# A change to a kernel

A Trainium2 kernel in raw Bass. Each change is traced through the code before it is run; then its result is given, and at the end why.

## The inputs

From the reference program:

~~~python
D_MODEL = 1024
BATCH = 1
SEQ = 256
DEPTH = 2
POOL_WINDOWS = (2, 4, 8, 16)
N_POOL_GROUPS = len(POOL_WINDOWS)
POOL_WIDTH = D_MODEL // 2
POOL_GROUP = POOL_WIDTH // N_POOL_GROUPS
RET_HEADS = 4
RET_QK_DIM = 64
RET_V_DIM = 128
RET_WIDTH = RET_HEADS * RET_V_DIM
RET_CHUNK = 128
ROPE_BASE = 10000.0
AB_SPLITS = (POOL_WIDTH,
             POOL_WIDTH + RET_HEADS * RET_QK_DIM,
             POOL_WIDTH + 2 * RET_HEADS * RET_QK_DIM,
             POOL_WIDTH + 2 * RET_HEADS * RET_QK_DIM + RET_WIDTH)
AB_IN = POOL_WIDTH + 2 * RET_HEADS * RET_QK_DIM + 2 * RET_WIDTH
AB_OUT_IN = POOL_WIDTH + RET_WIDTH
HGRN_HEADS = 8
HGRN_EXPAND = 128
HGRN_FDIM = HGRN_HEADS * HGRN_EXPAND
HGRN_V_DIM = D_MODEL // HGRN_HEADS
HGRN_CHUNK = 32
C_SPLITS = (HGRN_FDIM, 2 * HGRN_FDIM, 2 * HGRN_FDIM + D_MODEL)
C_IN = 2 * HGRN_FDIM + 2 * D_MODEL
PEER_HEADS = 8
PEER_NKEYS = 128
PEER_EXPERTS = PEER_NKEYS * PEER_NKEYS
PEER_KEY_DIM = 256
PEER_HALF = PEER_KEY_DIM // 2
def setup_inputs(seed=0):
    out = dict(first_inputs(seed))
    for name, value in second_inputs(seed + 1).items():
        if name != "x":
            out[name + "_2"] = value
    return out
def setup_inputs(seed=0):
    import zlib
    import numpy as np
    out = dict(_drawn_inputs(seed))
    spreads = {}
    factors = {'pool_scale': 3.306, 'ret_norm_g': 3.698, 'hgrn_norm_g': 4.118}
    for name, (base, spread) in spreads.items():
        noise = np.random.default_rng([zlib.crc32(name.encode()), seed]).standard_normal(out[name].shape)
        drawn = base * np.exp(spread * noise) if base else spread * noise
        out[name] = jnp.asarray(drawn.astype(out[name].dtype))
    for name, factor in factors.items():
        out[name] = (out[name] * factor).astype(out[name].dtype)
    return out
~~~

## The kernel

This version passes the check below. Parts that the changes do not touch are left out, as marked.

~~~python
from contextlib import ExitStack
import numpy as np
import concourse.bass as bass
from concourse import mybir
F32 = mybir.dt.float32
F32R = mybir.dt.float32r
BF16 = mybir.dt.bfloat16
U32 = mybir.dt.uint32
ALU = mybir.AluOpType
ACT = mybir.ActivationFunctionType
AX = mybir.AxisListType.X
P = 128
D = 1024
DC = D // P
T = 256
# ... lines 16 to 18 left out
SLOTS = 3
NEG = -3.0e38
HEADS = 8
# ... lines 22 to 39 left out
CCH = 32
# ... lines 41 to 83 left out
class Kernel:
    def __init__(self, nc, ctx, dram, out, stages):
        self.nc, self.d, self.out = nc, dram, out
        self.stages = stages
        self.first, self.kind, self.cols_before, self.rows_before = {}, [], [0], [0]
# ... lines 89 to 99 left out
        def sb(name, shape, dt=F32):
            return ctx.enter_context(nc.sbuf_tensor(name, shape, dt))
        def ps(name, shape):
            return ctx.enter_context(nc.psum_tensor(name, shape, F32))
        self.sem_names = []
        def sem(name):
            self.sem_names.append(name)
            return ctx.enter_context(nc.semaphore(name))
# ... lines 108 to 124 left out
        self.gate = self.gate_all[:, :, :, :, :]
# ... lines 126 to 130 left out
        self.col = [ps(f"col{i}", [P, 512]) for i in range(SLOTS)]
        self.misc = ps("misc", [P, 512])
        self.acc = [ps(f"acc{i}", [P, 512]) for i in range(4)]
# ... lines 134 to 136 left out
        self.used = sem("slab_used")
        self.evac = sem("column_evacuated")
# ... lines 139 to 181 left out
    def cols(self, s):
        n = self.cols_before[s.base]
# ... lines 184 to 186 left out
    def rows_in_slot(self, s, more=0):
        n = sum(self.kind[m] == "row" for m in range(s.slot, s.base, SLOTS)) + more
        return n if s.turn is None else s.turn + n
    def rows(self, s, more=0):
# ... lines 191 to 194 left out
    def gates_before(self, layer, late):
        peers = sum(name[:4] == "peer" for name in self.stages[:self.stages.index(f"peer{layer}")])
# ... lines 197 to 199 left out
    def gate_pass(self, layer, late):
        if late:
            return self.col, EARLY, self.gates_before(layer, 1)
# ... lines 203 to 224 left out
def view(t, at, *shape, p=P):
# ... lines 226 to 230 left out
    sizes = dict(zip(names[1:], shape[1:], strict=True))
# ... lines 232 to 243 left out
def sync_program(k, sp):
# ... lines 245 to 251 left out
        first = k.first[name]
# ... lines 253 to 270 left out
    def params(stage):
        if stage == "ab":
            ab = MixAB(k)
            for dst, name in ((ab.cos, "cos"), (ab.sin, "sin"), (ab.count, "pool_count"), (ab.pool_w, "pool_w"),
                              (ab.pool_scale, "pool_scale"), (ab.decay, "ret_decay")):
# ... lines 276 to 278 left out
        elif stage == "peer0":
            norm_param(1, ("ln_g", 1), ("ln_b", 1))
        elif stage == "c":
# ... lines 282 to 287 left out
        elif stage == "peer1":
            norm_param(1, ("ln_g", 3), ("ln_b", 3))
        elif stage == "s":
# ... lines 291 to 322 left out
    for n, stage in enumerate(k.stages):
        if stage[:4] == "peer":
            peer(n)
        else:
            for part in PARTS_OF[stage]:
                stream(f"{stage}_{part}", SLOTS if n == 0 and part == "in" else 0)
# ... lines 329 to 337 left out
def gpsimd_program(k, pool):
# ... lines 339 to 353 left out
    for name in k.stages:
        if name[:4] == "peer":
            peer(int(name[4]))
        else:
            for part in PARTS_OF[name]:
                stage(f"{name}_{part}", k.count[f"{name}_{part}"])
class Tensor:
# ... lines 361 to 369 left out
    def bank_free(self, s):
        k = self.k
        if s.base >= SLOTS and k.cols_before[s.base - SLOTS + 1]:
            self.pe.wait_ge(k.evac, k.cols(s - (SLOTS - 1)))
    def features(self, s, n=T, fresh=False, at=0):
# ... lines 375 to 378 left out
        for c in range(DC):
            if fresh and c % 4 == 0:
                self.w.next(k.x_ready, 2)
            ins = self.split_matmuls(k.col[s.slot][:, 0:n], (hi[:, c, :], lo[:, c, :]),
                                     (k.x_hi[:, c, at:at + n], k.x_lo[:, c, at:at + n]), c == 0, c == DC - 1)
        ins.then_inc(k.used, 1)
    def wide(self, s, c, banks, at=0):
        k = self.k
        self.slab_ready(s)
        for t in range(NT):
            cut = slice(at + t * P, at + (t + 1) * P)
            for half in range(2):
                n = slice(half * 512, (half + 1) * 512)
# ... lines 392 to 394 left out
    def rows(self, s, y_hi, y_lo, start, stop):
        k = self.k
        self.slab_ready(s)
        for t in range(NT):
            for half in range(2):
                cut, n = slice(t * P, (t + 1) * P), slice(half * 512, (half + 1) * 512)
                ins = self.split_matmuls(k.acc[t * 2 + half][:, :], (y_hi[:, cut], y_lo[:, cut]),
                                         (k.w_hi[s.slot][:, n], k.w_lo[s.slot][:, n]), start, stop,
                                         skip_group_check=True)
        ins.then_inc(k.used, 1)
    def transpose_x(self, src, meta, parts):
# ... lines 406 to 414 left out
        if meta is not None:
            self.w.next(k.meta_ready)
            for c in range(DC):
                ins = pe.transpose(k.misc[:, c * META:(c + 1) * META], meta[:, c * P:(c + 1) * P],
                                   k.ident[0:META, 0:META])
            ins.then_inc(k.xt, 1)
    def peer(self, layer):
        k, pe, w = self.k, self.pe, self.w
        first = k.first[f"wq{layer}"]
# ... lines 424 to 428 left out
        pe.wait_ge(k.evac, k.cols_before[first + HP])
# ... lines 430 to 439 left out
        first = k.first[f"u{layer}"]
# ... lines 441 to 445 left out
        for t in range(NT):
            pe.transpose(k.misc[:, t * P:(t + 1) * P], r.i1[t], k.ident[:, :])
            pe.transpose(k.acc[0][:, t * P:(t + 1) * P], r.gate[t], k.ident[:, :])
# ... lines 449 to 452 left out
        def gates(b, late, wait=True):
            banks, _, g0 = k.gate_pass(layer, late)
            pe.wait_ge(k.oh_ready, b.index() + (g0 + 1))
            if late and b.base % 2:
                pe.wait_ge(k.oh1_ready, b.half() + (k.scalar_onehots(layer) + 1))
            if wait:
                pe.wait_ge(k.g_used, b.index() + (g0 + 1 - SLOTS))
            for t in range(GB):
                for n in range(PARTS):
                    ins = pe.matmul(banks[b.slot][:, t * EARLY:(t + 1) * EARLY], k.oh1[:, b.base % 2, t, :],
                                    k.oh2[:, b.base % 2, n, t, :], start=n == 0, stop=n == PARTS - 1)
            ins.then_inc(k.g_full, 1)
        def gate_pass(late, slab):
            for n in range(HEAD):
                slab(n)
                gates(Slab(n), late, wait=n >= SLOTS)
            with pe.Fori(0, TURNS - 1) as i:
                for n in range(HEAD, HEAD + UNROLL):
                    slab(n, i * 2)
                    gates(Slab(n, i * 2), late)
            for n in range(BATCHES - UNROLL, BATCHES - 1):
                slab(n)
                gates(Slab(n), late)
            gates(Slab(BATCHES - 1), late)
# ... lines 477 to 481 left out
        pe.wait_ge(k.evac, k.cols_before[values])
        gate_pass(True, lambda n, i=None: None if n == 0 else self.row_slab(Slab(values + n, i)))
        first = values
# ... lines 485 to 493 left out
    def row_tail(self, end):
        k, pe = self.k, self.pe
        for t in range(NT):
            cut = slice(t * P, (t + 1) * P)
            for s in (Slab(end - SLOTS + n) for n in range(SLOTS)):
# ... lines 499 to 502 left out
                for half in range(2):
                    n = slice(half * 512, (half + 1) * 512)
                    ins = self.split_matmuls(k.acc[t * 2 + half][:, :], (c_hi[:, cut], c_lo[:, cut]),
                                             (k.w_hi[s.slot][:, n], k.w_lo[s.slot][:, n]), False, s.base == end - 1,
                                             skip_group_check=True)
# ... lines 508 to 533 left out
class Scalar:
# ... lines 535 to 546 left out
    def column(self, s, dst, func=ACT.Copy, n=T, src=None):
        k, act = self.k, self.act
        act.wait_ge(k.used, s.index(-1))
        src = k.col[s.slot][:, 0:n] if src is None else src(k.col[s.slot])
        act.activation(dst, src, func).then_inc(k.evac, 1)
# ... lines 552 to 555 left out
    def wide(self, last, parts, sem):
        k, act = self.k, self.act
        act.wait_ge(k.used, last + 1)
        for bank, dst, func in parts:
            act.activation(dst, bank[:, :], func).then_inc(sem, 1)
    def lead_x(self, tiles, meta=False):
# ... lines 562 to 569 left out
        if meta:
            w.next(k.xt)
            act.activation(k.x_hi[:, :, 0:META], k.misc[:, 0:DC * META].rearrange("p (c t) -> p c t", c=DC),
# ... lines 573 to 580 left out
        k, act, rows, cols = self.k, self.act, src.shape[0], src.shape[1]
# ... lines 582 to 589 left out
        for half in range(2):
# ... lines 591 to 596 left out
    def finish(self, name, end):
        k, act = self.k, self.act
        after = k.stages[k.stages.index(name) + 1:][:1]
        act.activation(k.small[:, 46:47], k.small[:, 47:48], ACT.Sqrt)
        if after == ("s",):
            self.w.next(k.meta, 16)
            self.square(MixS(k).meta, 2 * NT)
            self.tile_std(NT)
        self.split_lead(Slab(end))
        if name in RMS_AFTER:
            self.tile_squares(0, bool(after))
        else:
            self.tile_std(0)
        self.split_lead(Slab(end + 1))
        self.split_lead(Slab(end + 2))
        if name in RMS_AFTER:
            self.tile_squares(1, bool(after))
            if after:
                self.lead_x(range(NT))
        elif after != ("s",):
            self.lead_x([0])
            self.tile_std(1)
            self.lead_x([1])
        else:
            self.tile_std(1)
            for t in range(NT):
                self.tile_squares(t, True)
            self.lead_x(range(NT), meta=True)
    def peer(self, layer):
        k, act, w = self.k, self.act, self.w
        first = k.first[f"wq{layer}"]
# ... lines 628 to 636 left out
        first = k.first[f"u{layer}"]
# ... lines 638 to 644 left out
        for t in range(NT):
            w.next(k.m_ready)
            act.activation(r.gate[t], r.gate[t], ACT.Exp).then_inc(k.e_ready, 1)
# ... lines 648 to 650 left out
        act.activation(k.neg_i1[:, :], k.misc[:, 0:T], ACT.Copy, scale=-1.0).then_inc(k.i1_ready, 1)
# ... lines 652 to 705 left out
class Route:
    def __init__(self, k):
        lay = Lay(k, ROUTE)
        self.gate = [lay(SELS) for _ in range(NT)]
        self.i1 = [lay(SELS) for _ in range(NT)]
        self.i2 = [lay(SELS) for _ in range(NT)]
# ... lines 712 to 715 left out
        self.half = lay(HEADS, TOPK).bitcast(U32)
        self.half_b = lay(SELS).bitcast(BF16).rearrange("p (n two) -> p n two", two=2)
        self.sums = [lay(HEADS) for _ in range(NT)]
class Vector:
# ... lines 720 to 722 left out
    def rest_x(self, meta=False):
        k, dve, w = self.k, self.dve, self.w
        at, before = META if meta else 0, w.count(k.xhi)
        for half in range(2):
            for t in range(NT):
                dve.wait_ge(k.xhi, before + (3 if half == 0 and t else 2 * t + half + 1))
                cut = (slice(None), slice(4 * half, 4 * half + 4), slice(at + t * P, at + (t + 1) * P))
# ... lines 730 to 732 left out
        if meta:
            w.next(k.xhi)
            dve.tensor_tensor(k.x_lo[:, :, 0:META], k.misc[:, 0:DC * META].rearrange("p (c t) -> p c t", c=DC),
                              k.x_hi[:, :, 0:META].bitcast(F32), ALU.subtract).then_inc(k.x_ready, 1)
    def add_residual(self, t, last, alpha, ready=None):
# ... lines 738 to 742 left out
        for half in range(2):
            acc = k.acc[t * 2 + half][:, :]
            ins = dve.scalar_tensor_tensor(acc, k.h[:, t, half * 512:(half + 1) * 512], alpha, acc, ALU.mult, ALU.add)
# ... lines 746 to 756 left out
    def layer_norm(self, slot, last, in_psum):
# ... lines 758 to 761 left out
        for t in range(NT):
# ... lines 763 to 768 left out
            dve.tensor_scalar(k.small[:, 4 + t:5 + t], mean_var[:, t, 1:2], LN_EPS, None, ALU.add).then_inc(k.var, 1)
# ... lines 770 to 776 left out
            for half in range(2):
                cut, acc = slice(half * 512, (half + 1) * 512), k.acc[t * 2 + half][:, :]
                ins = dve.scalar_tensor_tensor(acc if in_psum else k.h[:, t, cut], acc, k.small[:, 12 + t:13 + t],
                                               bias[:, cut], ALU.mult, ALU.add)
                if not in_psum:
                    ins.then_inc(k.h_part, 1)
                elif half:
# ... lines 784 to 790 left out
    def mean_square(self, t, slot, first):
        k, dve, own = self.k, self.dve, self.own
        sums = k.small[:, 40 + 2 * t:41 + 2 * t]
        if t < NT:
            self.w.next(k.sq, 2)
            own.do(dve.tensor_tensor(sums, sums, k.small[:, 41 + 2 * t:42 + 2 * t], ALU.add))
# ... lines 797 to 799 left out
        dve.tensor_scalar(k.small[:, 4 + t:5 + t], sums, 1.0 / D, RMS_EPS, ALU.mult, ALU.add).then_inc(k.var, 1)
# ... lines 801 to 803 left out
    def rms_norm(self, t, slot, saved):
        k, dve = self.k, self.dve
        self.mean_square(t, slot, NT if slot == 2 else 0)
        for half in range(2):
            cut = slice(half * 512, (half + 1) * 512)
# ... lines 809 to 848 left out
    def route(self, t):
# ... lines 850 to 857 left out
        own.do(dve.tensor_tensor(cand.rearrange("p h (a b) -> p h a b", a=TOPK),
                                 halves[:, :, 0, :].unsqueeze(3).to_broadcast(shape),
                                 halves[:, :, 1, :].unsqueeze(2).to_broadcast(shape), ALU.add))
        own.join()
        best = r.gate[t].rearrange("p (h k) -> p h k", h=HEADS)
# ... lines 863 to 870 left out
        for half, dst in enumerate((r.i1[t], r.i2[t])):
# ... lines 872 to 885 left out
            own.do(dve.tensor_reduce(dst, pick, AX, ALU.add))
            own.join()
    def peer(self, layer):
# ... lines 889 to 893 left out
        for t in range(NT):
            w.next(k.e_ready)
            gate = r.gate[t].rearrange("p (h k) -> p h k", h=HEADS)
            own.do(dve.tensor_reduce(r.sums[t], gate, AX, ALU.add))
# ... lines 898 to 900 left out
            dve.tensor_tensor(gate, gate, r.sums[t].unsqueeze(2).to_broadcast([P, HEADS, TOPK]), ALU.mult)\
# ... lines 902 to 908 left out
        for n in range(PARTS):
            own.do(dve.tensor_copy(k.gate[:, :, n, :, :], rest.unsqueeze(3).to_broadcast([P, BATCHES, GB, 2])))
            own.join()
            if n + 1 < PARTS:
                own.do(dve.tensor_tensor(left, rest, k.gate[:, :, n, :, 0], ALU.subtract))
# ... lines 914 to 916 left out
        def onehots(b, late, wait=True):
            _, at, g0 = k.gate_pass(layer, late)
# ... lines 919 to 936 left out
            dve.tensor_tensor(k.oh2[:, slot, :, :, :].rearrange("p n t (i two) -> p n t i two", two=2),
                              mask.unsqueeze(1).to_broadcast(shape),
                              k.gate[:, bass.ds(b.index(), 1), :, :, :].rearrange("p b n t two -> p (b n) t two")
# ... lines 940 to 947 left out
        def gate_pass(step):
            for n in range(HEAD):
                step(n)
            with dve.Fori(0, TURNS - 1) as i:
                for n in range(HEAD, HEAD + UNROLL):
                    step(n, i * 2)
            for n in range(BATCHES - UNROLL, BATCHES):
                step(n)
        for n in range(2):
            onehots(Slab(n), 0, wait=k.gates_before(layer, 0) + n > 0)
        dve.wait_ge(k.evac, k.cols_before[k.first[f"u{layer}"] + EARLY])
        late_u = k.first[f"u{layer}"] + EARLY
        first = k.first[f"v{layer}"]
        def early(n, i=None):
# ... lines 962 to 964 left out
            elif n + 2 == BATCHES:
# ... lines 966 to 974 left out
        dve.wait_ge(k.evac, k.cols_before[first])
# ... lines 976 to 1024 left out
def scalar_program(k, act):
# ... lines 1026 to 1030 left out
    for name in k.stages:
# ... lines 1032 to 1039 left out
        e.finish(name, end)
class MixAB:
# ... lines 1042 to 1045 left out
    def __init__(self, k):
        self.k = k
        self.out = [k.col[0], k.col[2]]
        self.yT = [k.misc, k.col[1]]
# ... lines 1050 to 1054 left out
        self.decay = lay(RH, 3 * P)
        self.gain = lay(RH * P)
        self.u = lay(POOLG, self.PAD + T)
        self.win = [lay(POOLG, self.PAD + T) for _ in range(2)]
        self.pooled = lay(POOLG, T)
        self.x = [lay(2, T) for _ in range(2)]
        self.prod = [lay(2, T) for _ in range(4)]
        self.rot = [lay(2, T) for _ in range(2)]
# ... lines 1063 to 1070 left out
    def tensor(self, e):
        k, pe, w = self.k, e.pe, e.w
        m = k.m
        first = k.first["ab_in"]
        for n in range(8):
            e.features(Slab(first + n), fresh=n == 0)
        pe.wait_ge(k.evac, k.cols_before[first + 8])
        wide = [*k.col, k.misc]
# ... lines 1079 to 1090 left out
        for h in range(RH):
            rows = slice(h * self.HALF, (h + 1) * self.HALF)
            for src, to, out in ((0, slice(0, T), slice(0, T)), (1, slice(P, T), slice(T, T + P))):
# ... lines 1094 to 1101 left out
        for h in range(RH):
            w.next(m["ret_probs"])
            cut = slice(h * P, (h + 1) * P)
# ... lines 1105 to 1118 left out
    def scalar(self, e):
        k, act, w = self.k, e.act, e.w
        first = k.first["ab_in"]
# ... lines 1122 to 1126 left out
        e.wide(first + 8 + DC - 1, [(k.col[0], self.v[:, 0, :], ACT.Copy), (k.col[2], self.v[:, 1, :], ACT.Copy),
                                    (k.col[1], self.g[:, 0, :], ACT.Silu), (k.misc, self.g[:, 1, :], ACT.Silu)],
# ... lines 1129 to 1137 left out
    def vector(self, e):
        k, dve, w, own = self.k, e.dve, e.w, e.own
        m = k.m
        first = k.first["ab_in"]
# ... lines 1142 to 1144 left out
        dve.wait_ge(k.evac, first + POOLG)
        end = self.PAD + T
        for j in range(POOLG):
            for g in range(j, POOLG):
                at = self.PAD - (2 ** (g + 1) - 2 ** (j + 1))
                src = self.u if j == 0 else self.win[(j - 1) % 2]
                own.do(dve.tensor_tensor(self.win[j % 2][:, g, at:end], src[:, g, at:end],
                                         src[:, g, at - 2 ** j:end - 2 ** j], ALU.add))
# ... lines 1153 to 1158 left out
        dve.wait_ge(k.evac, first + 8)
        for n, (half, table) in enumerate(((0, self.cos), (1, self.sin), (1, self.cos), (0, self.sin))):
# ... lines 1161 to 1164 left out
        dve.tensor_tensor(self.rot[1], self.prod[2], self.prod[3], ALU.add).then_inc(m["rope_ready"], 1)
# ... lines 1166 to 1171 left out
        for h in range(RH):
            w.next(m["ret_scores"])
            dve.tensor_tensor(self.probs[:, h, :], k.acc[h][:, 0:3 * P], self.decay[:, h, :], ALU.mult)\
# ... lines 1175 to 1189 left out
        dve.tensor_scalar(self.var, self.mean_var[:, :, 1], LN_EPS, None, ALU.add).then_inc(k.var, 1)
# ... lines 1191 to 1195 left out
                n = t * RH + h
                own.do(dve.tensor_scalar(self.o[:, t, h * P:(h + 1) * P], self.out[t][:, h * P:(h + 1) * P],
                                         self.mean_var[:, n, 0:1], self.inv[:, n:n + 1], ALU.subtract, ALU.mult))
        own.join()
        dve.tensor_tensor(self.o, self.o, self.g, ALU.mult).then_inc(m["ret_y"], 1)
        for n in range(self.OUT_AHEAD, 8):
            if n >= 4 and n % 2 == 0:
                w.next(m["y_ready"])
# ... lines 1204 to 1209 stand in the diff
        self.banks = [*k.col, k.misc]
        lay = Lay(k, MIX)
        self.bound = lay(2, CH)
        self.restart = lay(T)
        self.causal = lay(P).bitcast(U32)
        self.gain = lay(CH)
        self.f = lay(CH, T)
        self.q = lay(CH, T)
# ... lines 1218 to 1223 left out
        self.ktok = lay(NT, CH, P)
        self.state = [lay(CH, P) for _ in range(3)]
        for spent in (self.b, self.f):
            room = spent.rearrange("p h t -> p (h t)")
            self.state += [room[:, j * D:(j + 1) * D].rearrange("p (h c) -> p h c", h=CH) for j in range(2)]
        self.max = lay(CH)
        self.exps = lay(2, CH)
        self.low, self.span = lay(CH), lay(CH)
        self.b_last = lay(CH, T // CCH)
# ... lines 1233 to 1241 stand in the diff
    def tensor(self, e):
        k, pe, w = self.k, e.pe, e.w
        m = k.m
        first = k.first["c_in"]
        for n in range(16):
            e.features(Slab(first + n), fresh=n == 0)
        for c in range(DC):
            e.wide(Slab(first + 16 + c), c, k.acc)
# ... lines 1250 to 1255 left out
        for t in range(NT):
            for h in range(CH):
                cut = slice(t * P, (t + 1) * P)
                ins = pe.matmul(self.block(k.acc, t, h), self.f[:, h, cut], self.q[:, h, cut],
# ... lines 1260 to 1264 left out
        w.next(m["c_kout"])
        for t in range(NT):
            for h in range(CH):
                ins = pe.transpose(self.block(k.acc, t, h), self.b[:, h, t * P:(t + 1) * P], k.ident[:, :])
                if h % 4 == 3:
                    ins.then_inc(m["c_koutT"], 1)
        gate_slabs(4)
        def intra(t):
# ... lines 1273 to 1325 stand in the diff
        for b in range(4):
            for c in range(2):
                for t in range(NT):
                    ins = pe.transpose(self.banks[b][:, c * T + t * P:c * T + (t + 1) * P],
                                       self.y[:, t, (2 * b + c) * P:(2 * b + c + 1) * P], k.ident[:, :])
            ins.then_inc(m["c_yT"], 1)
        e.row_stage("c_out", 8)
    def scalar(self, e):
        k, act, w = self.k, e.act, e.w
        m = k.m
        first = k.first["c_in"]
# ... lines 1337 to 1340 left out
        halves = (slice(0, CH // 2), slice(CH // 2, CH))
# ... lines 1342 to 1346 left out
        def exp(dst, half, ready, scale=1.0):
# ... lines 1348 to 1365 left out
        e.wide(first + 16 + DC - 1, [(k.acc[t * 2 + half], self.v[:, t, half * 512:(half + 1) * 512], ACT.Copy)
                                     for t in range(NT) for half in range(2)], m["c_wide"])
        def gates(*ns):
            for n in ns:
                e.column(Slab(first + 24 + n), self.g[:, n, :], ACT.Silu)
        gates(0, 1, 2, 3)
        for b in range(4):
            w.next(m["c_koutT"])
# ... lines 1374 to 1380 stand in the diff
                n = t * CH + h
                ins = act.activation(self.y[:, t, h * P:(h + 1) * P], self.block(k.acc, t, h), ACT.Square,
                                     accum_out=self.msq[:, n:n + 1])
# ... lines 1384 to 1391 stand in the diff
        m = k.m
        before = k.cols_before[k.first["c_in"]]
        w.next(k.mload[1], 16 * self.CONSTS)
        own.do(dve.tensor_tensor(self.max, self.bound[:, 0, :], self.bound[:, 1, :], ALU.max))
        own.do(dve.memset(self.probs, 0.0))
        own.join()
        dve.tensor_tensor(self.exps, self.bound, self.max.unsqueeze(1).to_broadcast([P, 2, CH]), ALU.subtract)\
           .then_inc(m["c_lb"], 1)
        w.next(m["c_lbe"])
        own.do(dve.tensor_tensor(self.max, self.exps[:, 0, :], self.exps[:, 1, :], ALU.add))
# ... lines 1402 to 1406 left out
        own.do(dve.tensor_scalar(self.span, self.low, -1.0, 1.0, ALU.mult, ALU.add))
        own.join()
        dve.wait_ge(k.evac, before + 8)
        for h in range(CH):
            ins = dve.tensor_scalar(self.f[:, h, :], self.f[:, h, :], self.span[:, h:h + 1], self.low[:, h:h + 1],
                                    ALU.mult, ALU.add)
        ins.then_inc(m["c_f"], 1)
        w.next(m["c_f"])
        own.do(dve.tensor_scalar(self.key, self.f, -1.0, 1.0, ALU.mult, ALU.add))
        w.next(m["c_logf"], 2)
        for h in range(CH):
            ins = dve.tensor_tensor_scan(self.b[:, h, :], self.restart, self.log[:, h, :], 0.0, ALU.mult, ALU.add)
        ins.then_inc(m["c_b"], 1)
        w.next(m["c_b"])
        by_chunk = self.b.rearrange("p h t -> p (h t)").rearrange("p (n c) -> p n c", c=CCH)
        last = self.b_last.rearrange("p h n -> p (h n)")
        own.do(dve.tensor_copy(last, by_chunk[:, :, CCH - 1]))
        w.next(m["c_exps"], 4)
        own.join()
        dve.tensor_tensor(by_chunk, last.unsqueeze(2).to_broadcast([P, CH * T // CCH, CCH]), by_chunk, ALU.subtract)\
           .then_inc(m["c_diff"], 1)
        dve.wait_ge(k.evac, before + 16)
# ... lines 1429 to 1432 left out
        for b in range(4):
            w.next(m["c_scores"])
            t, h = divmod(4 * b, CH)
            dve.copy_predicated(self.probs[:, t, h:h + 4, :], self.causal.unsqueeze(1).to_broadcast([P, 4, P]),
                                k.acc[b][:, :].rearrange("p (h c) -> p h c", h=4)).then_inc(m["c_probs"], 1)
        def finish(t):
            cut = slice(t * CH, (t + 1) * CH)
            w.next(m["c_msq"])
            dve.tensor_scalar(self.var[:, cut], self.msq[:, cut], 1.0 / P, LN_EPS, ALU.mult, ALU.add)\
               .then_inc(k.var, 1)
            w.next(k.std)
            own.do(dve.reciprocal(self.inv[:, cut], self.std[:, cut]))
            own.join()
            for b in range(2):
                n = t * CH + b * 4
                ins = dve.tensor_tensor(self.y[:, t, b * 512:(b + 1) * 512].rearrange("p (h c) -> p h c", h=4),
                                        k.acc[n // 4][:, :].rearrange("p (h c) -> p h c", h=4),
# ... lines 1450 to 1470 stand in the diff
        for n in range(8):
            if n % 2 == 0:
                w.next(m["c_yT"])
            own.do(dve.scalar_tensor_tensor(self.yT[:, n, :], self.banks[n // 2][:, n % 2 * T:(n % 2 + 1) * T],
                                            self.gain[:, n:n + 1], self.g[:, n, :], ALU.mult, ALU.mult))
            own.join()
            e.coef(self.yT[:, n, :], Slab(first + n))
class MixS:
    XS = SW // P
    CONVS = XS + 2 * SG
    TAPS, SC_TAPS = 4, 3
# ... lines 1482 to 1499 left out
    def __init__(self, k):
        self.k = k
        self.banks = [*k.col, k.misc]
# ... lines 1503 to 1509 left out
        self.after = lay(P)
# ... lines 1511 to 1522 left out
        self.t = [lay(NT + 1, SH) for _ in range(5)]
        self.msq, self.var, self.std, self.inv = (lay(NT * SG) for _ in range(4))
        self.state = lay(NT, SW)
        low = Lay(k, 2 * D, MIX)
        self.dt_rows = low(TM)
        self.conv = [low(TM) for _ in range(SLOTS)]
        self.silu = [low(TM) for _ in range(SLOTS)]
        self.weighted = [low(self.UNIT, P) for _ in range(2)]
# ... lines 1531 to 1533 left out
        room = k.gate.rearrange("p b n t two -> p (b n t two)").bitcast(F32)
# ... lines 1535 to 1543 left out
    def tile(self, t):
        return (slice(0, META), META) if t == self.M else (slice(META + t * P, META + (t + 1) * P), P)
    def group(self, g):
        return slice(g * self.GW, (g + 1) * self.GW)
    def gate_banks(self, first):
        return [self.k.col[(first + self.INS - 3 + t) % SLOTS] for t in range(NT)]
    def tensor(self, e):
        k, pe, w = self.k, e.pe, e.w
        m = k.m
        first = k.first["s_in"]
        before = k.cols_before[first]
        def slab(n):
# ... lines 1556 to 1558 left out
            elif n < self.GATED:
# ... lines 1560 to 1567 left out
        def gate_slab(s, j):
            e.slab_ready(s)
            if j == 0:
                pe.wait_ge(k.evac, before + self.INS - 1)
            c = j % 4 * 2
            for t, bank in enumerate(self.gate_banks(first)):
                if c == 0 and j:
                    w.next(m["s_zc"])
                cut = slice(META + t * P, META + (t + 1) * P)
                for i in range(2):
                    n = slice(i * 512, (i + 1) * 512)
                    ins = e.split_matmuls(bank[:, :], (k.x_hi[:, c + i, cut], k.x_lo[:, c + i, cut]),
# ... lines 1580 to 1583 left out
        def time_steps():
            pe.wait_ge(k.evac, before + 1)
            for t in (0, 1, self.M):
                cut, rows = self.tile(t)
                ins = pe.transpose(k.misc[0:rows, t * SH:(t + 1) * SH], self.dt_rows[0:SH, cut], k.ident[0:SH, 0:SH])
            ins.then_inc(m["s_dt"], 1)
        def prefix_sums():
            w.next(m["s_a"])
            for t in (0, 1, self.M):
                _, rows = self.tile(t)
                at = t * SH
                pe.matmul(k.misc[0:rows, at:at + SH], self.tri[0:rows, 0:rows], self.a[0:rows, t, :],
                          start=True, stop=True)
                at += 96
                ins = pe.matmul(k.misc[:, at:at + SH], self.ones[0:rows, :], self.a[0:rows, t, :],
                                start=True, stop=True)
            ins.then_inc(m["s_cs"], 1)
        def b_tokens():
            pe.wait_ge(m["s_silu"], SG)
            for b, t in enumerate((0, self.M)):
# ... lines 1604 to 1607 left out
        def cb():
            pe.wait_ge(m["s_silu"], 2 * SG)
            w.next(m["s_btok"], 2)
            for t in range(NT):
                cut, _ = self.tile(t)
# ... lines 1613 to 1625 left out
        def states(g):
# ... lines 1627 to 1631 left out
            for t, source in ((0, self.M), (1, 0)):
                _, rows = self.tile(source)
                b = 1 if source == self.M else 0
                ins = pe.matmul(self.pair[t][:, 0:self.GW], self.btok[0:rows, b, g * P:(g + 1) * P],
                                self.xdecay[0:rows, b, self.group(g)], start=True, stop=True)
            ins.then_inc(m["s_st"], 1)
        def from_states(g):
            w.next(m["s_state"])
            for t in range(NT):
                cut, _ = self.tile(t)
                ins = pe.matmul(self.pair[t][:, 0:self.GW], self.bc[:, SG + g, cut], self.state[:, t, self.group(g)],
# ... lines 1643 to 1652 left out
        def products(j):
            t, u = divmod(j, self.UNITS)
# ... lines 1655 to 1657 left out
            for r in range(self.UNIT):
                h = u * self.UNIT + r
                at = h % SR * SP_
                ins = pe.matmul(k.misc[:, at:at + SP_], self.weighted[j % 2][:, r, :],
# ... lines 1662 to 1664 left out
        for n in range(self.SLABS):
# ... lines 1666 to 1676 left out
            g, at = divmod(n - self.STATE, self.GC)
# ... lines 1678 to 1698 left out
        pe.wait_ge(k.evac, k.cols_before[first + self.SLABS])
# ... lines 1700 to 1704 left out
    def scalar(self, e):
        k, act, w = self.k, e.act, e.w
        m = k.m
        first = k.first["s_in"]
        before = k.cols_before[first]
        last = self.TAPS - 1
        def silu(n):
            act.wait_ge(k.evac, before + n + 1)
# ... lines 1713 to 1718 left out
        def last_tap(n):
# ... lines 1720 to 1722 left out
            act.activation(self.conv[n % SLOTS], k.col[(first + n) % SLOTS][:, 0:TM], ACT.Copy,
                           scale=self.conv_w[:, n - 1, last:last + 1]).then_inc(m["s_tap"], 1)
        def gate(q):
            for t, bank in enumerate(self.gate_banks(first)):
# ... lines 1727 to 1730 left out
                act.activation(self.z[:, t, q * 512:(q + 1) * 512], bank[:, :], ACT.Copy).then_inc(m["s_zc"], 1)
        def squares(t):
            w.next(m["s_gated"])
            for g in range(SG):
                ins = act.activation(self.x[:, t, self.group(g)], self.y[:, t, self.group(g)], ACT.Square,
# ... lines 1736 to 1738 left out
        for n in range(self.SLABS):
# ... lines 1740 to 1748 left out
            if n == 8:
                w.next(m["s_diff"])
                act.activation(self.sums, self.sums, ACT.Exp).then_inc(m["s_exp2"], 1)
                for b, t in enumerate((0, self.M)):
                    w.next(m["s_btokT"])
                    _, rows = self.tile(t)
# ... lines 1755 to 1766 left out
            if n >= self.INS and n < self.GATED and (n - self.INS) % 4 == 3:
                gate((n - self.INS) // 4)
# ... lines 1769 to 1773 left out
        for g in range(SG):
            for t in range(NT):
                at = t * SG + g
                ins = act.activation(self.y[:, t, self.group(g)], self.y[:, t, self.group(g)], ACT.Copy,
# ... lines 1778 to 1795 left out
    def per_head(self, s, rows=P):
        return s.unsqueeze(2).to_broadcast([rows, s.shape[1], SP_])
    def vector(self, e):
# ... lines 1799 to 1801 left out
        first = k.first["s_in"]
        before = k.cols_before[first]
# ... lines 1804 to 1810 left out
        def conv(n):
            w.next(m["s_tap"])
            out, col, last = self.conv[n % SLOTS], k.col[(first + n) % SLOTS], self.TAPS - 1
            for tap in range(last - 1, -1, -1):
                late = last - tap
                ins = dve.scalar_tensor_tensor(out[:, late:], col[:, 0:TM - late], self.conv_w[:, n - 1, tap:tap + 1],
                                               out[:, late:], ALU.mult, ALU.add)
# ... lines 1818 to 1820 left out
            ins.then_inc(k.evac, 1)
        def two_heads(s, i):
            return s[:, 2 * i:2 * i + 2]
        def x_tokens(i):
            w.next(m["s_xsT"])
            cut, psum = slice(i * P, (i + 1) * P), self.seg[i % 2]
# ... lines 1827 to 1842 left out
        def states(g):
            w.next(m["s_st"])
            psum = [bank[:, 0:self.GW] for bank in self.pair]
            cut = self.group(g)
            own.do(dve.tensor_copy(self.state[:, 0, cut], psum[0]))
            own.do(dve.tensor_tensor(self.heads(self.state[:, 1, cut]), self.heads(psum[0]),
                                     group_heads(self.sums[:, 1, 0, :], g), ALU.mult))
            own.join()
            dve.tensor_tensor(self.state[:, 1, cut], self.state[:, 1, cut], psum[1], ALU.add).then_inc(m["s_state"], 1)
        def from_states(g):
# ... lines 1853 to 1858 left out
            for t in range(NT):
                w.next(m["s_yoffm"])
                y = self.y[:, t, self.group(g)]
                ins = dve.tensor_tensor(y, y, self.pair[t][:, 0:self.GW], ALU.add)
# ... lines 1863 to 1870 left out
        def decays(j):
            t, u = divmod(j, self.UNITS)
# ... lines 1873 to 1880 left out
        def weigh(j):
            t, u = divmod(j, self.UNITS)
# ... lines 1883 to 1889 left out
        def add_group(n):
            t, g = divmod(n, SG)
# ... lines 1892 to 1895 left out
            y = self.y[:, t, self.group(g)]
            dve.tensor_tensor(y, y, k.misc[:, 0:self.GW], ALU.add).then_inc(m["s_ysum"], 1)
        def short_copy(g):
            at = first + self.GATED + 3 * g
            dve.wait_ge(k.used, at + 1)
            dve.tensor_copy(self.sc_c, k.col[at % SLOTS][:, 0:self.SC_N]).then_inc(k.evac, 1)
        def short_conv(g):
            at = first + self.GATED + 3 * g + 1
            x, y = k.col[at % SLOTS][:, 0:self.SC_N], self.sc_y[:, g, :]
            dve.wait_ge(k.used, at + 1)
            dve.wait_ge(k.evac, k.cols_before[at])
# ... lines 1907 to 1909 left out
            for tap in range(1, self.SC_TAPS):
                own.join()
                ins = dve.scalar_tensor_tensor(y, x[:, tap:tap + T], self.sc_w[:, g, tap:tap + 1], y, ALU.mult, ALU.add)
                if tap < self.SC_TAPS - 1:
                    own.do(ins)
            ins.then_inc(k.evac, 1)
        def short_gate(g):
            at = first + self.GATED + 3 * g + 2
            dve.wait_ge(k.used, at + 1)
            dve.wait_ge(k.evac, k.cols_before[at])
            y = self.sc_y[:, g, :]
            dve.tensor_tensor(y, y, k.col[at % SLOTS][:, 0:T], ALU.mult).then_inc(k.evac, 1)
        def gate(t):
# ... lines 1923 to 1926 left out
        for n in range(self.SLABS + 2):
            if n == 2:
                w.next(m["s_dt"])
                x = self.t[4]
                for t in (0, 1, self.M):
                    rows = self.tile(t)[1]
                    own.do(dve.tensor_tensor(part(x, t), k.misc[0:rows, t * SH:(t + 1) * SH], self.dt_bias[0:rows, :], ALU.add))
# ... lines 1934 to 1937 left out
            if n == 4:
# ... lines 1939 to 1941 left out
                dve.tensor_scalar(self.t[2], z, 1.0, None, ALU.add).then_inc(m["s_w"], 1)
# ... lines 1943 to 1947 left out
                own.do(dve.tensor_tensor(self.t[0], self.t[0], self.dt, ALU.add))
# ... lines 1949 to 1953 left out
                own.do(dve.scalar_tensor_tensor(self.dt, self.t[4], 0.0, self.dt, ALU.max, ALU.add))
            if n == 5:
# ... lines 1956 to 1959 left out
                own.do(dve.tensor_tensor(self.dt, self.dt, self.t[0], ALU.add))
# ... lines 1961 to 1963 left out
            if n == 7:
                w.next(m["s_cs"])
                for t in (0, 1, self.M):
                    rows = self.tile(t)[1]
                    own.do(dve.tensor_copy(self.sums[0:rows, 0, t, :], k.misc[0:rows, t * SH:(t + 1) * SH]))
                    own.do(dve.tensor_copy(self.sums[:, 1, t, :], k.misc[:, 96 + t * SH:96 + (t + 1) * SH]))
# ... lines 1970 to 1980 left out
            g, at = divmod(n - self.STATE, self.GC)
# ... lines 1982 to 1985 left out
            if n == self.DECAY:
                own.join()
                w.next(m["s_xtok"], self.XS)
                for bank in self.seg:
                    own.do(dve.tensor_copy(bank[:, self.UNIT * P:], self.after))
# ... lines 1991 to 1999 left out
            if self.SILU <= n - 1 < self.SILU + NT:
                gate(n - 1 - self.SILU)
            if n == self.SILU + 4:
                w.next(m["s_msq"], NT)
                dve.tensor_scalar(self.var, self.msq, 1.0 / self.GW, RMS_EPS, ALU.mult, ALU.add).then_inc(k.var, 1)
            g, at = divmod(n - self.GATED - 1, 3)
            if 0 <= g < self.SC:
                (short_copy, short_conv, short_gate)[at](g)
            if n == 0:
                dve.wait_ge(k.used, first + 1)
                dve.tensor_copy(self.dt_rows[0:SH, :], k.col[first % SLOTS][0:SH, 0:TM]).then_inc(k.evac, 1)
            elif n < self.INS:
# ... lines 2012 to 2018 left out
        dve.wait_ge(k.evac, k.cols_before[out])
# ... lines 2020 to 2024 left out
def build(nc, dram, out, stages):
    with ExitStack() as ctx:
        k = Kernel(nc, ctx, dram, out, stages)
        block = ctx.enter_context(nc.Block())
        @block.sync
        def _(sp):
            sync_program(k, sp)
        @block.gpsimd
        def _(pool):
            gpsimd_program(k, pool)
        @block.scalar
        def _(act):
            scalar_program(k, act)
        @block.tensor
        def _(pe):
            tensor_program(k, pe)
        @block.vector
        def _(dve):
# ... lines 2043 to 2046 left out
def arrange(inputs):
# ... lines 2048 to 2050 left out
    half = [np.concatenate([np.arange(at + h * 64 + lo, at + h * 64 + lo + 32) for h in range(RH)])
            for lo in (0, 32) for at in (512, 768)]
# ... lines 2053 to 2058 left out
    d["c_gate"] = columns(w[:, 3 * D:4 * D])
    d["c_out"] = a["c_w_out"][0].reshape(8, P, D)
    for n, (wq, sub, u, v) in enumerate(((a["peer_w_q"][0], None, a["peer_u"][0], a["peer_v"][0]),
# ... lines 2062 to 2085 left out
    decay = np.where(diff >= 0, np.exp(log_gamma[:, None, None] * np.maximum(diff, 0)), 0.0) * 64 ** -0.5
    d["ret_decay"] = np.ascontiguousarray(np.concatenate([decay, decay[:, :, :P]], 2).transpose(1, 0, 2))\
# ... lines 2088 to 2090 left out
    d["restart"] = np.tile((np.arange(T) % CCH != 0).astype(np.float32), (P, 1))
    s, c = np.arange(P)[:, None], np.arange(P)[None, :]
    d["chunk_causal"] = ((s // CCH == c // CCH) & (c >= s)).astype(np.float32)
# ... lines 2094 to 2126 left out
~~~

## The check

Each version is built for the chip and then run in the instruction-level simulator with its race detector on. The run must end, and the outputs must be finite and agree with the reference within bounds. A version can fail by a data race, a semaphore race, a deadlock, NaN or inf, wrong values, a read of memory that it has not written, or a refusal by the build. The simulator fills memory that was never written with NaN and refuses most reads of bytes that still belong to an earlier tile.

## Change 1, to the kernel above

~~~diff
--- before.py
+++ after.py
@@ -1204,6 +1204,7 @@
             e.coef(self.y[:, n, :], Slab(out + n))
 class MixC:
     CONSTS = 4
+    PER_TILE = P // CCH
     OUT_AHEAD = 0
     def __init__(self, k):
         self.k = k
@@ -1233,9 +1234,15 @@
         self.msq, self.var, self.std, self.inv = (lay(NT * CH) for _ in range(4))
         self.yT = self.f
         self.y = self.key.rearrange("p h t -> p (h t)").rearrange("p (t c) -> p t c", t=NT)
-    def outer_bank(self, step):
-        acc = self.k.acc
-        return ((acc[2], acc[3], self.k.misc) if step < 9 else (acc[0], acc[1], self.k.misc))[step % 3]
+    GROUPS = ((0, 0), (0, 1), (1, 0), (1, 1))
+    def chunks(self, t):
+        return range(t * self.PER_TILE, min((t + 1) * self.PER_TILE, T // CCH - 1))
+    def states_before(self, group):
+        return sum(len(self.chunks(t)) for t, _ in self.GROUPS[:group])
+    def outer_banks(self, t):
+        k, gate = self.k, self.k.first["c_gate"]
+        spare = [k.col[(gate + n) % SLOTS] for n in (3, 4)]
+        return [k.misc, spare[0], *([k.acc[2], k.acc[3]] if t == 0 else [spare[1]])]
     def block(self, banks, t, h):
         n = t * CH + h
         return banks[n // 4][:, n % 4 * P:(n % 4 + 1) * P]
@@ -1273,53 +1280,39 @@
             for h in range(CH):
                 pe.matmul(self.block(k.acc, t, h), self.probs[:, t, h, :], self.v[:, t, h * P:(h + 1) * P],
                           start=h % 4 == 0, stop=False, skip_group_check=True)
-        def outer(step):
-            n, half = divmod(step, 2)
-            t, j = divmod(n, P // CCH)
-            rows = slice(j * CCH, (j + 1) * CCH)
-            if step in (9, 10):
-                pe.wait_ge(m["c_y"], 1)
-            elif step >= SLOTS:
-                pe.wait_ge(m["c_state"], step - SLOTS + 1)
+        def outers(group):
+            t, half = self.GROUPS[group]
+            if group:
+                pe.wait_ge(m["c_state"], self.states_before(group))
             for h in range(half * 4, half * 4 + 4):
-                ins = pe.matmul(self.outer_bank(step)[:, h % 4 * P:(h % 4 + 1) * P], self.ktok[rows, t, h, :],
-                                self.v[rows, t, h * P:(h + 1) * P], start=True, stop=True)
+                for n, bank in zip(self.chunks(t), self.outer_banks(t), strict=True):
+                    rows = slice(n % self.PER_TILE * CCH, (n % self.PER_TILE + 1) * CCH)
+                    ins = pe.matmul(bank[:, h % 4 * P:(h % 4 + 1) * P], self.ktok[rows, t, h, :],
+                                    self.v[rows, t, h * P:(h + 1) * P], start=True, stop=True)
             ins.then_inc(m["c_state_psum"], 1)
-        def cross(n, half):
-            t, j = divmod(n, P // CCH)
-            rows = slice(j * CCH, (j + 1) * CCH)
-            pe.wait_ge(m["c_state"], 2 * (n - 1) + half + 1)
+        def cross(group):
+            t, half = self.GROUPS[group]
+            pe.wait_ge(m["c_state"], self.states_before(group) + len(self.chunks(t)))
             for h in range(half * 4, half * 4 + 4):
-                ins = pe.matmul(self.block(k.acc, t, h)[rows, :], self.q[:, h, n * CCH:(n + 1) * CCH],
-                                self.state[n - 1][:, h, :], start=False, stop=j == 3, skip_group_check=True)
-            if j == 3 and half == 1:
+                for n in range(max(1, t * self.PER_TILE), (t + 1) * self.PER_TILE):
+                    rows = slice(n % self.PER_TILE * CCH, (n % self.PER_TILE + 1) * CCH)
+                    ins = pe.matmul(self.block(k.acc, t, h)[rows, :], self.q[:, h, n * CCH:(n + 1) * CCH],
+                                    self.state[n - 1][:, h, :], start=False, stop=h % 4 == 3, skip_group_check=True)
+            if half:
                 ins.then_inc(m["c_out"], 1)
         w.next(m["c_ktok"], 4)
-        outer(0)
-        outer(1)
-        outer(2)
+        pe.wait_ge(k.evac, k.cols_before[first + 28])
+        outers(0)
         intra(0)
-        for n in (1, 2, 3):
-            outer(2 * n + 1)
-            cross(n, 0)
-            outer(2 * n + 2)
-            cross(n, 1)
+        outers(1)
+        cross(0)
         gate_slabs(5)
-        pe.wait_ge(m["c_state"], 8)
+        outers(2)
+        cross(1)
         intra(1)
-        cross(4, 0)
-        cross(4, 1)
-        outer(9)
-        outer(10)
-        cross(5, 0)
-        outer(11)
-        cross(5, 1)
-        outer(12)
-        outer(13)
-        cross(6, 0)
-        cross(6, 1)
-        cross(7, 0)
-        cross(7, 1)
+        outers(3)
+        cross(2)
+        cross(3)
         gate_slabs(6, 7)
         pe.wait_ge(k.evac, k.cols_before[first + 32])
         w.next(m["c_y"], 2)
@@ -1374,7 +1367,7 @@
             t, h = divmod(4 * b, CH)
             act.activation(self.ktok[:, t, h:h + 4, :], k.acc[b][:, :].rearrange("p (h d) -> p h d", h=4), ACT.Copy)\
                .then_inc(m["c_ktok"], 1)
-        gates(4)
+        gates(4, 5)
         for t in range(NT):
             w.next(m["c_out"])
             for h in range(CH):
@@ -1384,8 +1377,6 @@
             ins.then_inc(m["c_msq"], 1)
             cut = slice(t * CH, (t + 1) * CH)
             e.std(self.var[:, cut], self.std[:, cut])
-            if t == 0:
-                gates(5)
         gates(6, 7)
     def vector(self, e):
         k, dve, w, own = self.k, e.dve, e.w, e.own
@@ -1450,21 +1441,22 @@
                                         self.inv[:, n:n + 4].unsqueeze(2).to_broadcast([P, 4, P]), ALU.mult)
             ins.then_inc(m["c_y"], 1)
         decay = self.log.rearrange("p h (n c) -> p h n c", c=CCH)[:, :, :, CCH - 1]
-        for step in range(2 * (T // CCH - 1)):
-            n, half = divmod(step, 2)
+        for group, (t, half) in enumerate(self.GROUPS):
             w.next(m["c_state_psum"])
-            if n:
-                dve.wait_ge(m["c_state"], step - 1)
-            for h in range(half * 4, half * 4 + 4):
-                new = self.outer_bank(step)[:, h % 4 * P:(h % 4 + 1) * P]
-                if n:
-                    ins = dve.scalar_tensor_tensor(self.state[n][:, h, :], self.state[n - 1][:, h, :],
-                                                   decay[:, h, n:n + 1], new, ALU.mult, ALU.add)
-                else:
-                    ins = dve.tensor_copy(self.state[0][:, h, :], new)
-            ins.then_inc(m["c_state"], 1)
-            if step == 8:
-                finish(0)
+            step = self.states_before(group)
+            for n, bank in zip(self.chunks(t), self.outer_banks(t), strict=True):
+                if step:
+                    dve.wait_ge(m["c_state"], step)
+                for h in range(half * 4, half * 4 + 4):
+                    new = bank[:, h % 4 * P:(h % 4 + 1) * P]
+                    if n:
+                        ins = dve.scalar_tensor_tensor(self.state[n][:, h, :], self.state[n - 1][:, h, :],
+                                                       decay[:, h, n:n + 1], new, ALU.mult, ALU.add)
+                    else:
+                        ins = dve.tensor_copy(self.state[0][:, h, :], new)
+                ins.then_inc(m["c_state"], 1)
+                step += 1
+        finish(0)
         finish(1)
         first = k.first["c_out"]
         dve.wait_ge(k.evac, k.cols_before[first])
~~~

### Trace

1. The hunks in order.
 - `PER_TILE = P // CCH` gives 4.
 - `outer_bank` gives way to `GROUPS`, `chunks`, `states_before` and `outer_banks`. The banks are `misc`, two `k.col` banks, and `acc[2]`, `acc[3]` for t == 0.
 - Tensor side: `outers(group)` and `cross(group)` replace the stepwise versions. Waits change on `c_state`, `c_y` and `evac`, and the order of `intra` and `gate_slabs(5)` changes.
 - Scalar side: `gates(4, 5)` now precedes the squares, and the later `gates(5)` goes.
 - Vector side: the state loop runs by group, and `finish(0)` moves to after the loop.

2. Counts. T // CCH = 8, so `chunks(0)` is 0..3 and `chunks(1)` is 4..6. `states_before` gives 0, 4, 8, 11, with 14 in total. `outer_banks(0)` has four entries and `outer_banks(1)` has three, so both strict zips match. Each group makes one `c_state_psum` increment and the vector loop takes one per group, 4 against 4. The vector loop makes one `c_state` increment per chunk: 4, 4, 3, 3.

3. Bank identity. Let g = `k.first["c_gate"]`, the slab that the code also reaches as `first + 24`. Column slab g+n uses `k.col[(g+n) % 3]`. `spare[0]` is therefore the bank of gate slabs 0, 3 and 6, and `spare[1]` that of gate slabs 1, 4 and 7. Gate slab 5 uses the third column bank.

4. Group 0 on TensorE writes `misc`, `spare[0]`, `acc[2]` and `acc[3]`. Are their earlier readers finished? `w.next(m["c_ktok"], 4)` covers the ScalarE copies out of all four acc banks. `pe.wait_ge(k.evac, k.cols_before[first + 28])` counts columns through gate slab 3, whose evacuation frees `spare[0]`. Scalar runs `gates(0, 1, 2, 3)` before the ktok copies, so this wait cannot deadlock. `misc` was already an outer bank at this point. Group 0 closes.

5. Row tiles. Chunk n takes ktok rows from partition 32·(n % 4), so different chunks within a group use different row groups. The Trainium skill's PSUM page says different row tiles must not write one bank at once. Within a group each chunk has its own bank: chunk 0 in `misc`, 1 in `spare[0]`, 2 in `acc[2]`, 3 in `acc[3]`; then 4 in `misc`, 5 in `spare[0]`, 6 in `spare[1]`. Each bank also keeps the same row group from group to group. The matmuls write closed 128-column blocks with start and stop. No conflict among them.

6. Reuse. `outers(1)` waits for `c_state` 4, so all four group 0 reads are done. `outers(2)` waits for 8 and `outers(3)` for 11. `intra(1)` overwrites `acc[2]` and `acc[3]` after the wait for 8, so their vector reads have ended. `intra(0)` touches only `acc[0]` and `acc[1]`.

7. `cross`. Group 0 waits for 4 and reads half 0 of states 0..2. Group 1 waits for 8. Group 2 waits for 11 and reads states 3..6 half 0, where state 3 came in group 0 and states 4..6 in group 2. Group 3 waits for 14. `start` in `intra` precedes each `cross` on the same banks. Vector order in group 2: n = 4 waits for 8 and reads state[3] half 0, then waits 9 and 10 cover n = 5 and 6. States 3 and 4 lie in the room of `b`, and 5 and 6 in that of `f`. PE read both before group 0, and the vector writes follow `c_state_psum`. Numerically the recurrence holds.

8. Group 2 on `spare[1]`. The writer is `outers(2)`: chunk 6, `spare[1]`, the bank that holds gate slab 4. Its reader is scalar's `gates(4, 5)`, through `act.activation(dst, src, func).then_inc(k.evac, 1)`. Does TensorE see that increment before writing? The `evac` wait before `outers(0)` stops at `first + 28`, meaning slabs 0..3 only. Slab 4 would need `cols_before[first + 29]`.

9. Could `gate_slabs(5)` supply it? It calls for slab `first + 29`, and `bank_free` waits for `k.cols(s - (SLOTS - 1))`, whose base is `first + 27`: gate slabs 0..2. That frees the third bank and does not name slab 4. The body of `gate_slabs` is left out; the printed bank rule for its slab asks only this much.

10. Could another chain supply it? `outers(2)` waits for `c_state` 8, incremented by VectorE. VectorE in groups 0 and 1 waits on `c_state_psum` from TensorE and on its own `c_state`. Before that it waited for `c_scores` and for `evac` at before+16. None of these follows scalar's gate 4 read. `c_ktok` is incremented by scalar instructions in front of that read, so reaching 4 says nothing of the next activation. The first `c_out` wait comes after `gates(4, 5)` on scalar, and is a wait by scalar, not a signal to TensorE. The later `bank_free` of slab 7 does need slab 4, but it is issued after `outers(3)`.

11. So TensorE's write of `spare[1]` in `outers(2)` and ScalarE's read of gate slab 4 from the same bank and all its quadrants are unordered. Scalar normally gets there early, after the fourth ktok copy, but only time separates them. The overview page of the skill states that engines synchronize only through semaphores. If scalar is late, the `g` column 4 is damaged or the bank collides.

12. Remaining places. `gate_slabs(6, 7)` overwrites both spares after `cross(3)` waited for 14, so all vector reads are over. Gate 5 on scalar needs PE's `gate_slabs(5)`, which needs only `c_state` 4. No cycle appears. `finish(0)` after the loop needs `c_msq` from scalar, which needs `c_out` 1 after `cross(1)`. Scalar's `std` waits for `var` from `finish(0)`, and PE does not wait on `c_y` until the end, so the dropped `c_y` wait is covered: `acc[0]` and `acc[1]` are no longer outer banks.

13. Weighing. Counts, states, row tiles and liveness close. The one open access is chunk 6 of group 2 into `spare[1]`, with no printed edge from the slab 4 evacuation. It is missing on every schedule as an ordering, though values would usually come out right. The forecast is a report by the race detector; the remaining doubt lies in the unprinted `gate_slabs` and `slab_ready`.

Verdict before the run: it fails with a data race (chance of passing: 14 in 100).

### Result

The version failed with a data race.

~~~text
PsumBankConflict: PSUM bank conflict (core 0): PE WRITE(col0) and the earlier Activation READ(col0) both use PSUM bank 0, partitions 0-31, and nothing orders them: the earlier instruction is Activation instruction #841 and engine PE is only synchronized with Activation instructions through #840.
Prior Instruction I-2363 : ACT Activation wait:S[slab_used]>=325 out=[dt.float32@work_set+23960:[[32768, 128], [1, 256]]] in=[dt.float32@col0_set:[[512, 128], [1, 256]], 0, 1, 0] func=ActivationFunctionType.Silu  update:S[column_evacuated]++1
Current Instruction I-7807 :  PE Matmult out=[dt.float32@col0_set:[[512, 128], [1, 128]]] in=[dt.float32@work_set+2119064:[[32768, 32], [1, 128]], dt.float32@work_set+2125208:[[32768, 32], [1, 128]]] start_tensor_calc=True stop_tensor_calc=True tile_size=(32, 128) tile_position=(64, 0) 
~~~

## Trying a fix

Step 8 found it: tile_position (64, 0) is chunk 6 of `outers(2)` in `spare[1]`, which is col0; Activation #841 is the Silu read of gate slab 4. PE knows ScalarE only through #840. The repair must make PE wait for that slab's `evac`.

~~~diff
--- before.py
+++ after.py
@@ -1308,4 +1308,5 @@
         cross(0)
         gate_slabs(5)
+        pe.wait_ge(k.evac, k.cols_before[first + 29])
         outers(2)
         cross(1)
~~~

`cols_before[first + 29]` counts the columns through gate slab 4, so the read of col0 ends before chunk 6 is written. `gate_slabs(4)` stands earlier on PE and ScalarE reads slab 4 before any wait on `c_out`, so no cycle forms. Slab 5's uncounted increment follows the counted ones on ScalarE. `outers(3)` inherits the order. A fault hidden behind this one, perhaps in left-out lines, is the remaining risk, and a modest one. Chance of passing: 88 in 100.

The patched version passed the check.

The pass confirms that the missing order was the one between ScalarE's evacuation of gate slab 4 and the write by `outers(2)`; it says nothing of timing, and the patched version was not run on a chip. The patch cures the fault. It gives up only the freedom of `outers(2)`, and of what stands behind it on PE, to start before that evacuation, and keeps the whole change.

## Why change 1 failed

Two engines may use one PSUM bank and the same partitions only with an order between them; the rule is the message's own. Before the change `outer_bank` used only `acc` banks and `misc`, never a column bank, so no gate slab was at stake.

A chip could be harmed too. The PSUM page of the Trainium skill says that a TensorE write and a ScalarE read on one bank and quadrant at once raise `PSUM_COLLISION`, with wrong data for the reader. Whether the two would overlap there was not run.

The trace in hindsight. Steps 8 and 10 decided it: step 8 named the writer, the reader and the wait that stops at slab 3, and step 10 ruled out the other chains.

Step 13 is too narrow in calling the write of group 2 the one open access. `outers(3)` writes chunk 6 into the same `spare[1]`, and its wait for `c_state` 11 does not order it after the slab 4 read either. In the patched version the one wait in front of `outers(2)` covers both.

Step 9 rested on the left-out body of `gate_slabs`, and step 13 kept that doubt with `slab_ready`. The message settles both: neither supplies the missing order. The pass of the patched version is consistent with the closed steps 4 to 7 and with the absence of a cycle in step 12.

To carry over. When a change borrows a rotating PSUM column bank for another purpose, check for each borrowed bank that the write is ordered, by a wait of the writing engine or through a chain of waits, after the evacuation of the last slab that used that bank before it, since a wait that covers one borrowed bank may stop one slab short for the next.
